# A change to a kernel

A Trainium2 kernel in raw Bass. Each change is traced through the code before it is run; then its result is given, and at the end why.

## The inputs

From the reference program:

~~~python
D_MODEL = 1024
BATCH = 1
SEQ = 512
DEPTH = 2
N_MIXERS = 2
N_LRU = (DEPTH + 1) // 2
N_FOX = DEPTH // 2
D_RNN = D_MODEL
LRU_BLOCKS = 16
LRU_BLOCK_DIM = D_RNN // LRU_BLOCKS
CONV_WIDTH = 4
LRU_C = 8.0
N_HEADS = 16
HEAD_DIM = D_MODEL // N_HEADS
Q_BLOCK = 128
D_FF = 4 * D_MODEL
EPS = 1e-6
NEG_INF = -1e30
N_A = DEPTH // 2
N_B = DEPTH - N_A
HEAD_DIM_2 = 64
N_HEADS_2 = D_MODEL // HEAD_DIM_2
N_META = 16
BLOCK = 128
PAD = BLOCK - N_META
D_DECAY_LORA = max(32, int(round(1.8 * D_MODEL ** 0.5 / 32)) * 32)
D_AAA_LORA = max(32, int(round(1.8 * D_MODEL ** 0.5 / 32)) * 32)
D_MV_LORA = max(32, int(round(1.3 * D_MODEL ** 0.5 / 32)) * 32)
D_GATE_LORA = max(32, int(round(0.6 * D_MODEL ** 0.8 / 32)) * 32)
D_FF_2 = int(math.ceil(8 * D_MODEL / 3 / 256)) * 256
CONV_WIDTH_2 = 3
GN_EPS = 64e-5
RMS_EPS = 1e-6
_drawn_inputs = setup_inputs
def setup_inputs(seed=0):
    out = dict(first_inputs(seed))
    for name, value in second_inputs(seed + 1).items():
        if name != "x":
            out[name + "_2"] = value
    return out
def setup_inputs(seed=0):
    import zlib
    import numpy as np
    out = dict(_drawn_inputs(seed))
    spreads = {}
    factors = {'mix_norm': 3.589,
     'lru_b_r': 4.889,
     'lru_b_i': 3.22,
     'fox_q_gain': 8.0,
     'fox_k_gain': 8.0,
     'norm_mix_g_2': 5.287,
     'norm_ffn_g_2': 5.079,
     'ffn_conv_b_2': 24.083,
     'rw_w1_2': 8.0,
     'rw_w2_2': 8.0,
     'rw_a0_2': 4.724,
     'rw_a1_2': 4.767,
     'rw_a2_2': 4.781,
     'rw_lnx_g_2': 64.0,
     'rw_lnx_b_2': 64.0,
     'kv_norm_g_2': 29.882,
     'final_norm_g_2': 8.089,
     'rw_kk_2': 2.825}
    for name, (base, spread) in spreads.items():
        noise = np.random.default_rng([zlib.crc32(name.encode()), seed]).standard_normal(out[name].shape)
        drawn = base * np.exp(spread * noise) if base else spread * noise
        out[name] = __import__('jax').numpy.asarray(drawn.astype(out[name].dtype))
    for name, factor in factors.items():
        out[name] = (out[name] * factor).astype(out[name].dtype)
    return out
~~~

## The kernel

This version passes the check below. Parts that the changes do not touch are left out, as marked.

~~~python
from contextlib import ExitStack
import concourse.bass as bass
from concourse import mybir
F32 = mybir.dt.float32
ALU = mybir.AluOpType
ACT = mybir.ActivationFunctionType
AX = mybir.AxisListType.X
P = 128
D = 1024
KT = D // P
SEQ = 512
META = 16
TOK = SEQ + META
HEADS = 16
HD = 64
EPS = 1e-6
GN_EPS = 64e-5
NEG = -1e30
# ... lines 19 to 27 left out
NB = 4
# ... lines 29 to 33 left out
        self.base = {}
    def add(self, name, readers):
        self.base[name] = len(self.readers)
# ... lines 37 to 41 left out
        self.units = []
        self.base = {}
    def add(self, name, units):
        self.base[name] = len(self.units)
# ... lines 46 to 52 left out
def plan_product(k, name, src, cols, readers, kc=None):
    rows = src.shape[0]
# ... lines 55 to 57 left out
    for c0, c1 in cols:
# ... lines 59 to 70 left out
    units, done = [], k.psum.base[name]
# ... lines 72 to 96 left out
def product(pe, k, name, rhs, ready, after=None, width=None):
    rows, nk, kc, groups = k.products[name]
    g = k.psum.base[name]
    u = k.weights.base[name]
    first = True
# ... lines 102 to 130 left out
        first = False
# ... lines 132 to 149 left out
        self.sem, self.base = sem, base
# ... lines 151 to 158 left out
def plan_seven(k, name, src, pairs, row0=0, nk=None, s1_apart=True):
# ... lines 160 to 168 left out
    rows = src[row0 * P:(row0 + nk) * P, :]
    units = []
    for n, (c1, c2) in enumerate(pairs):
# ... lines 172 to 185 left out
    pairs, nk, whole, norm = k.sevens[name]
# ... lines 187 to 195 left out
def product_seven(pe, k, name, X, S, T, hw, ready, summed, turned=False, ahead=None, apart=False, before=None, within=None):
    pairs, nk, whole, norm = k.sevens[name]
# ... lines 198 to 288 left out
def combine(dve, k, name, n, t, u, hw, add, before=None, middle=None, late=None, early=None):
    before = before or (lambda e, q, w: None)
# ... lines 291 to 324 left out
        self.sem, self.each, self.base = sem, each, each * before
# ... lines 326 to 338 left out
        before, k.n_quarters = k.n_quarters, k.n_quarters + len(columns)
# ... lines 340 to 347 left out
        units = []
# ... lines 349 to 718 left out
def build(nc, A, out):
# ... lines 720 to 723 left out
    k.psum, k.weights, k.products, k.n_used = Psum(), Weights(), {}, 0
    with ExitStack() as ctx:
        def sb(name, shape):
            return ctx.enter_context(nc.sbuf_tensor(name, shape, F32))
        def sem(name):
            return ctx.enter_context(nc.semaphore(name))
        k.sem = sem
        k.pp = [ctx.enter_context(nc.psum_tensor(f"pp{i}", [P, 2, 512], F32)) for i in range(NB)]
        k.bank = [k.pp[i // 2][:, i % 2, :] for i in range(8)]
# ... lines 733 to 736 left out
        k.mask_le = sb("mask_le", [P, P])
        k.mask_lt = sb("mask_lt", [P, P])
        k.par = sb("par", [P, 5 * P])
        k.small = sb("small", [P, 64])
        k.sq = sb("sq", [P, 3, TOK])
# ... lines 742 to 753 left out
        def work(at, *shape):
            n = 1
            for s in shape:
                n *= s
            assert at + n <= k.NW, (at, n, k.NW)
            v = k.arena[:, k.w0 + at:k.w0 + at + n]
            if len(shape) == 2:
                v = v.rearrange("p (a b) -> p a b", a=shape[0])
            if len(shape) == 3:
                v = v.rearrange("p (a b c) -> p a b c", a=shape[0], b=shape[1])
            return v
        k.work = work
# ... lines 766 to 773 left out
        k.made = sem("constants_made")
        k.masks = sem("chunk_masks_made")
# ... lines 776 to 781 stand in the diff
        k.h_ready = sem("h_ready")
        k.step = sem("dve_step")
# ... lines 784 to 798 left out
        def _(sp):
            load_inputs(sp, k)
            sp.wait_ge(k.made, 1)
# ... lines 802 to 809 left out
        def _(pool):
# ... lines 811 to 815 left out
        def _(pe):
# ... lines 817 to 820 left out
        def _(act):
# ... lines 822 to 827 left out
        def _(dve):
# ... lines 829 to 832 left out
def link(dve, k, ins):
    k.n_step += 1
    ins.then_inc(k.step, 1)
    dve.wait_ge(k.step, k.n_step)
def param_rows(A):
    rows = []
# ... lines 839 to 863 left out
    at, k.col, copies = 0, {}, []
# ... lines 865 to 882 left out
def pcol(k, name, t=0):
    return k.par[:, k.col[name] + t:k.col[name] + t + 1]
# ... lines 885 to 887 left out
def load_rows(eng, k, copies):
    for c in copies:
        landed = k.rows_landed if c[0] == 0 else k.rest_landed
        if len(c) == 4:
            t, r, m, src = c
            eng.dma_start(k.prow[r:r + m, t, :], src).then_inc(landed, 16)
        else:
            t, r, m, src, h = c
            eng.dma_start(k.prow[r:r + 1, t, h * HD:(h + 1) * HD], src).then_inc(landed, 16)
def first_rows(k):
    return sum(c[0] == 0 for c in k.param_copies)
def load_inputs(sp, k):
    for t in range(4):
        sp.dma_start(k.xrow[:, t, :], k.A["x"][0, t * P:(t + 1) * P, :]).then_inc(k.x_landed[t], 16)
    sp.dma_start(k.mrow[0:META, :], k.A["meta_tokens_2"]).then_inc(k.loaded, 16)
def load_later_inputs(sp, k):
    sp.wait_ge(k.made, WRI_CLEARED)
    for j, name in enumerate(("lru_w_r", "lru_w_i")):
        for h in range(2):
            sp.dma_start(k.wri[h * HD:(h + 1) * HD, j, :, h * HD:(h + 1) * HD],
                         k.A[name][0].rearrange("(f h) d e -> h d f e", h=2)[h]).then_inc(k.wri_loaded, 16)
    load_rows(sp, k, k.param_copies[first_rows(k):])
    sp.dma_start(k.small[0:HEADS, 48:49], k.A["fox_b_f"].rearrange("a n -> n a")).then_inc(k.rest_landed, 16)
# ... lines 911 to 916 stand in the diff
            free = k.weights.units[u - RING][1]
            if isinstance(free[0], str):
                sp.wait_ge(k.full if free[0] == "full" else k.used, free[1])
            else:
                for count, n, i in free:
                    count.wait(sp, n, i)
        for p0, p1, t0, t1, w, src in copies:
            sp.dma_start(k.ring[p0:p1, u % RING, t0:t1, 0:w], src).then_inc(k.w_landed[u % RING], 16)
def make_constants(pool, k):
# ... lines 926 to 933 left out
    pool.memset(k.mask_le[:, :], 0.0).then_inc(k.made, 1)
    pool.memset(k.mask_lt[:, :], 0.0).then_inc(k.made, 1)
    pool.memset(k.small[:, 40:41], EPS).then_inc(k.made, 1)
    pool.memset(k.small[:, 41:42], GN_EPS).then_inc(k.made, 1)
# ... lines 938 to 943 left out
    for h in range(2):
        pool.wait_ge(k.made, 13 + h)
        pool.memset(k.pair[h * HD:(h + 1) * HD, h * HD:(h + 1) * HD], 1.0).then_inc(k.made, 1)
# ... lines 947 to 965 left out
        def keep(at, op, base, pattern, row, fill=0.0):
# ... lines 967 to 1030 left out
        mm = pe.transpose(k.pp[g % NB][:, 0, (t - 1) * P:t * P], k.prow[:, t, :], k.ident[:, :])
# ... lines 1032 to 1041 left out
        mm = pe.matmul(k.pp[g % NB][:, h, 0:hw], k.ones[:, :], k.sq[:, 1, h * hw:(h + 1) * hw], start=False, stop=True)
# ... lines 1043 to 1047 left out
        mm = pe.transpose(k.pp[g % NB][0:b - a, t // 4, t % 4 * P:(t % 4 + 1) * P], k.rs[:, a:b], k.ident[:, :])
# ... lines 1049 to 1069 left out
def root(act, k, name):
    g, hw = k.psum.base[name], k.norms[name][1]
    filled(act, k, g)
    freed(k, g, act.activation(halves(k.rs[:, 0:2 * hw]), k.pp[g % NB][:, :, 0:hw], ACT.Sqrt, bias=k.small[:, 40:41],
                               scale=1.0 / D))
def stage_scale(k, gains, t0, outs=None, square=False, late=False, last=False):
# ... lines 1076 to 1083 left out
    src = k.x_before = list(k.x_ready)
# ... lines 1085 to 1087 left out
    def scale(e, f):
# ... lines 1089 to 1133 left out
def h_tile(k, t0, src=None):
    src = src if src is not None else k.h[:, :, 1:TOK + 1]
# ... lines 1136 to 1163 left out
def plan_pairs(k, name, scaled):
    k.x_name, k.x_ready = name, []
    for n in range(2):
        second = (k.x_written, k.n_x + 1)
        first = (k.x_written, k.n_x + 2) if scaled else seventh(k, name, n, THREE)
# ... lines 1169 to 1229 left out
    xb, xc, r, i, T, gate = k.xb, k.xc, k.lr, k.li, k.lT, k.lgate
    made, lam_s, conv, ix_s, ta, m2_s, ms_s, gelu, y_s = (k.sem("lru_" + n) for n in (
        "pad", "lam", "conv_ready", "ix_ready", "exp_ready", "m2_ready", "m_ready", "gelu_ready", "y_ready"))
# ... lines 1233 to 1261 left out
        e.activation(le, la, ACT.Exp, scale=-1.0).then_inc(lam_s, 1)
        e.wait_ge(lam_s, 2)
        e.activation(la, le, ACT.Ln, bias=1.0).then_inc(lam_s, 1)
# ... lines 1265 to 1354 left out
def stage_mlp(k, l):
    t0, hw = META, SEQ // 2
    hb = k.h_base
    NF = FF // P
    NU, NQ, KU, KD = 2, 3, KT // 2, NF // 4
# ... lines 1360 to 1363 left out
    at = NF * SEQ
# ... lines 1365 to 1386 left out
    def pe(e):
# ... lines 1388 to 1406 left out
        product_seven(e, k, downs[0], hid_a, Sd, Td, hw, ready_a, down_s, apart=True,
                      ahead={TWO: lambda: q.left(e, NQ - 1, 1), SEVEN: lambda: q.left(e, NQ - 1, 2),
# ... lines 1409 to 1412 left out
    def pairs(p):
# ... lines 1414 to 1422 left out
        return e.activation(block(n, i, h), tiled(bank), ACT.Relu, scale=sign)
# ... lines 1424 to 1442 left out
    def dve(e):
        def up_add(n):
            def add(e, q, w, y, op, g):
                f = pair_tile(q, n)
                ins = e.tensor_tensor(hid[:, f:f + 2, q[1] * hw:(q[1] + 1) * hw], w, y, op)
# ... lines 1448 to 1472 left out
        for name, sums in zip(downs, (down_s, down_sb)):
            for n in range(2):
                final = l == 1 and name == downs[1] and n == 1
                before, add = residual_adds(k, name, n, t0, hw, product, last=name == downs[1],
                                            first=k.x_first_half if final else None)
# ... lines 1478 to 1493 left out
def plan_tokens(k, name, src, cols, spans, readers):
    n = (len(spans) + 1) // 2
    units, groups = [], list(range(cols[0], cols[1], GW))
# ... lines 1497 to 1519 left out
def read_tokens(k, name, eng, me, v, scales):
    groups, spans, n = k.products[name]
    g = k.psum.base[name]
    for c in range(len(groups)):
        for j in range(0, len(spans), 2):
            if k.psum.readers[g] == me:
                filled(eng, k, g)
                for h, (a, b) in enumerate(spans[j:j + 2]):
                    m = b - a
                    o, i, by = v[0:m, j + h, c * GW:(c + 1) * GW], k.pp[g % NB][0:m, h, 0:GW], scales[0:m, j + h:j + h + 1]
# ... lines 1530 to 1535 left out
def stage_fox(k):
# ... lines 1537 to 1540 left out
    NQ = D // GW
# ... lines 1542 to 1550 left out
    k.psum.add(f"fox_sum{NQ - 1}", ["act"] * 4)
    plan_seven(k, "fox_v1", w_in, [(2 * D + 3 * GW, 2 * D + 2 * GW)])
    last_tile = len(k.psum.readers)
    plan_seven(k, "fox_out", w_out, [(2 * n * GW + GW, 2 * n * GW) for n in range(2)])
# ... lines 1555 to 1562 stand in the diff
    sq = o[:, 4:8, :]
    tq, uq = (k.sq[:, 2, 0:SEQ].rearrange("p (j n) -> p j n", j=2), o[:, 3, :].rearrange("p (j n) -> p j n", j=2))
    pT = k.work(at, 3, NC)
# ... lines 1566 to 1583 stand in the diff
    at_v = 2 * KT * 2 * SEQ
    Sq = [k.work(at_v + i * KH * GW, KH, GW) for i in range(3)]
    Sv = [raw[:, 0:2, :].rearrange("p a b -> p (a b)").rearrange("p (t n) -> p t n", t=KH),
          o[:, 0:2, :].rearrange("p a b -> p (a b)").rearrange("p (t n) -> p t n", t=KH),
          raw[:, 2:4, :].rearrange("p a b -> p (a b)").rearrange("p (t n) -> p t n", t=KH)]
    Tq = T + [k.work(at_v + 3 * KH * GW, KH, hw)]
# ... lines 1590 to 1596 stand in the diff
    scaled_s, root_s = k.sem("fox_raw_scaled"), k.sem("fox_head_root")
    def first_sums(e):
# ... lines 1599 to 1605 left out
    def pe(e):
        product(e, k, "fox_f", h_tile(k, t0), h_wait(e, k, hb))
        def sums(n):
            for j in range(4):
                t, g = 4 * n + j, k.psum.base[f"fox_sum{n}"] + j
                take(e, k, g)
                e.wait_ge(raw_s, t + 1)
# ... lines 1613 to 1624 left out
        e.wait_ge(diff_s, 1)
        product_seven(e, k, "fox_v0", X, Sv, T, hw, lambda i, kk: None, vsum_s[0], turned=True)
        sums(NQ - 1)
# ... lines 1628 to 1670 stand in the diff
                values((n - 4) // 2)
        def ready_out(i, kk):
            if i in (ONE, TWO):
                e.wait_ge(o_s, 2 * kk + i + 1 if start_early else KT)
            elif i in NEEDS:
                oin_s.wait(e, NEEDS[i])
        product_seven(e, k, "fox_out", o, So, T, hw, ready_out, osum_s)
    def act(e):
        e.preload_act_table_set("natural_log_exp_and_others")
        was_read(e, k, k.psum.base["fox_f"])
        e.activation(az[0:HEADS, :], zf[0:HEADS, :], ACT.Abs, bias=k.small[0:HEADS, 48:49]).then_inc(f_s, 1)
        e.activation(zf[0:HEADS, :], zf[0:HEADS, :], ACT.Identity, bias=k.small[0:HEADS, 48:49]).then_inc(f_s, 1)
        e.wait_ge(f_s, 2)
        e.activation(az[0:HEADS, :], az[0:HEADS, :], ACT.Exp, scale=-1.0).then_inc(f_s, 1)
        e.wait_ge(f_s, 3)
        e.activation(az[0:HEADS, :], az[0:HEADS, :], ACT.Ln, bias=1.0).then_inc(f_s, 1)
        def roots(n):
            for j in range(4):
# ... lines 1689 to 1692 left out
                freed(k, g, e.activation(halves(rsq[:, t % 2, 0:SEQ]), k.pp[g % NB][:, :, 0:hw], ACT.Ln,
                                         bias=k.small[:, 40:41], scale=1.0 / HD))
# ... lines 1695 to 1710 stand in the diff
                t = 4 * n + j
                e.wait_ge(scaled_s, 2 * n + j // 2 + 1)
                if n:
                    filled(e, k, k.psum.base[f"fox_sum{n - 1}"] + j)
                e.activation(sq[:, t % 4, :], raw[:, t % 8, :], ACT.Square).then_inc(raw_s, 1)
        was_read(e, k, k.psum.base["fox_roots"])
        def v_scaled(n):
            for q, i in (((0, 0), TWO), ((1, 0), FOUR), ((1, 1), None), ((0, 1), THREE)):
                if i is None:
                    e.wait_ge(v_raw, n + 1)
                else:
                    was_read(e, k, seventh(k, f"fox_v{n}", 0, i))
                for t in (2 * q[1], 2 * q[1] + 1):
                    part = v[:, t, v_col(n, q):v_col(n, q) + GW]
                    e.activation(part, part, ACT.Copy, scale=k.small[:, 50 + t:51 + t]).then_inc(v_s, 1)
        was_read(e, k, seventh(k, f"fox_qk{NQ - 1}", 0, THREE))
        keep_first(e, k, "fox_v0", 0, tq, hw)
        v_scaled(0)
        roots(NQ - 1)
        was_read(e, k, seventh(k, "fox_v0", 0, THREE))
# ... lines 1731 to 1750 stand in the diff
            if 0 <= n - 2 < HEADS:
                copies(n - 2)
        e.wait_ge(o_s, KT)
        for n in range(2):
            keep_first(e, k, "fox_out", n, to, hw)
    def dve(e):
        g = k.psum.base["fox_f"]
        filled(e, k, g)
        freed(k, g, e.tensor_tensor(halves(zf[0:HEADS, :]), k.pp[g % NB][0:HEADS, :, 0:hw], halves(k.rs[0:HEADS, 0:SEQ]), ALU.mult))
        def decay():
            e.wait_ge(f_s, 4)
            link(e, k, e.tensor_scalar(zf[0:HEADS, :], zf[0:HEADS, :], -1.0, 0.0, ALU.mult, ALU.max))
# ... lines 1763 to 1769 stand in the diff
                f = (4 * n + (0 if quarter[0] else 2)) % 8
                out = raw[:, f:f + 2, quarter[1] * hw:(quarter[1] + 1) * hw]
                ins = e.tensor_tensor(out, w, y, op)
# ... lines 1773 to 1777 left out
                ins = e.tensor_tensor(out, out, by_token(k, quarter, hw), ALU.mult)
# ... lines 1779 to 1781 left out
        def v_add(n):
            def add(e, quarter, w, y, op, g):
                t, c = 2 * quarter[1], v_col(n, quarter)
                ins = e.tensor_tensor(v[:, t:t + 2, c:c + GW], w, y, op)
                if g is None:
                    ins.then_inc(v_raw, 1)
# ... lines 1788 to 1796 left out
                    weight_sums(e, k, "fox_v0", 0, Sv, vsum_s[0], 0)
            return f
# ... lines 1799 to 1815 stand in the diff
            combine(e, k, f"fox_qk{n}", 0, tq, uq, hw, raw_add(n), middle=next_weights(n))
            if n + 1 < NQ:
                filled(e, k, seventh(k, f"fox_qk{n}", 0, THREE))
                weight_sums(e, k, f"fox_qk{n + 1}", 0, Sq, qsum_s[n + 1], 1)
            if n == 0:
                decay()
# ... lines 1822 to 1828 stand in the diff
            weight_sums(e, k, "fox_v1", 0, Sv, vsum_s[1], 0)
        combine(e, k, "fox_v0", 0, tq, uq, hw, v_add(0), middle=next_v)
        filled(e, k, seventh(k, "fox_v0", 0, THREE))
        weight_sums(e, k, "fox_v1", 0, Sv, vsum_s[1], 1)
# ... lines 1833 to 1856 stand in the diff
            if 0 <= n - 1 < HEADS:
                scale(n - 1)
            if n >= 5 and n % 2:
                outs((n - 5) // 2)
        e.wait_ge(o_s, KT)
# ... lines 1862 to 1866 left out
        for n in range(2):
            before, add = residual_adds(k, "fox_out", n, t0, hw)
            combine(e, k, "fox_out", n, to, uo, hw, add, before,
                    middle=(lambda e: weight_sums(e, k, "fox_out", 1, So, osum_s, 0)) if n == 0 else None,
                    late=(lambda e: weight_sums(e, k, "fox_out", 1, So, osum_s, 1)) if n == 0 else None)
# ... lines 1872 to 1892 stand in the diff
DECAY = 0.6065306597126334
TAIL = 32
def stage_rwkv_project(k):
# ... lines 1896 to 1898 left out
    src = k.x_before = list(k.x_ready)
# ... lines 1900 to 1929 left out
    KU = KT // 2
# ... lines 1931 to 1951 left out
    v_s = k.sem("rw_v_ready")
# ... lines 1953 to 2103 left out
    def act(e):
# ... lines 2105 to 2107 left out
        def roots(half):
            g = half_tile[half]
            e.wait_ge(half_sum, half + 1)
            e.activation(rsn[:, SPAN[half]], k.pp[g % NB][:, half, 0:hw], ACT.Ln, bias=k.small[:, 40:41],
                         scale=1.0 / D).then_inc(rooted, 1)
# ... lines 2113 to 2354 left out
def stage_rwkv_chunks(k):
# ... lines 2356 to 2364 left out
    at = 0
# ... lines 2366 to 2382 left out
    at = k.h0
# ... lines 2384 to 2391 left out
    A_, K_, V_, R_, B_ = range(5)
    a = k.rw_s
    def cols(i, f, c, before=0, n=CH):
# ... lines 2395 to 2399 left out
    bank = [k.bank[2 * (k.rw_bonus[f] % NB) + i] for f in (6, 7, 5, 4) for i in range(2)]
# ... lines 2401 to 2408 left out
    def narrow(b, at=0):
# ... lines 2410 to 2728 left out
    def pool(e):
# ... lines 2730 to 2741 left out
        def masked(dst, i, b):
            shape = [P, KT, CH // (2 * b), b]
            mask = upper_half(k.cm[:, i:i + 1, :], b).to_broadcast(shape)
# ... lines 2745 to 2784 left out
def stage_rwkv_out(k):
# ... lines 2786 to 2808 left out
    KH = KT // 2
    o_s, t_s = weight_steps(k, 2), input_steps(k, 4 * KH)
    at_t = 3 * KT * TOK
    T = [k.work(at_t + i * KH * hw, KH, hw) for i in range(3)]
    t, u_ = (k.work(at_t + 3 * KH * hw + i * 2 * hw, 2, hw) for i in range(2))
    rs = k.work(KT * TOK, 4, TOK)
    sq = k.work(KT * TOK + 4 * TOK, 4, TOK)
# ... lines 2816 to 2818 left out
    def pe(e):
# ... lines 2820 to 2826 left out
        def gate(u):
# ... lines 2828 to 2856 left out
    def act(e):
# ... lines 2858 to 2868 left out
        for u in range(NG):
            for f in (2 * u, 2 * u + 1):
# ... lines 2871 to 2874 left out
                freed(k, g, e.activation(halves(rs[:, f % 4, :]), k.pp[g % NB][:, :, 0:hw], ACT.Ln, bias=k.small[:, 41:42],
                                         scale=1.0 / HD))
# ... lines 2877 to 2908 left out
def stage_ffn(k, l):
# ... lines 2910 to 2913 left out
    NF = FF2 // P
    NU = FF2 // GW
# ... lines 2916 to 2919 left out
    KU, KD = KT // 2, NF // 2
    at = 0
# ... lines 2922 to 2931 left out
    td, ud = t[:, :, 0:hd], u[:, :, 0:hd]
    Td = [k.work(free + i * KD * hd, KD, hd) for i in range(3)]
# ... lines 2934 to 2941 stand in the diff
    sum_pairs(k, hb, X, Tu, hw, tu_s)
    k.first_sums[norm] = lambda e: [weight_sums(e, k, up, 0, Su, up_s, i) for i in range(2)]
    def slot(n, gate, j):
        return 4 * (n % 2) + (0 if gate else 2) + j
    def channel(n, gate, j):
        return 2 * n + j + (0 if gate else NF)
    def pe(e):
# ... lines 2949 to 2953 left out
        def ready_down(i, kk):
            if i in (ONE, TWO):
                e.wait_ge(hid_s, 2 * kk + i + 1)
# ... lines 2957 to 2960 left out
    def act(e):
        def taps(n, gate):
            e.wait_ge(second if gate else first, n + 1)
            for j in range(2):
                if n >= 2:
                    e.wait_ge(hid_s, 2 * (n - 2) + j + 1)
                i, f = slot(n, gate, j), channel(n, gate, j)
                e.activation(cv[:, i, :], ub[:, i, 0:N_OUT], ACT.Identity, scale=pcol(k, f"ffn_w{l}0", f),
                             bias=pcol(k, f"ffn_b{l}", f)).then_inc(tap, 1)
        keep_first(e, k, up, 0, t, hw)
        root(e, k, norm)
        for n in range(NU):
            taps(n, True)
            taps(n, False)
# ... lines 2975 to 2981 stand in the diff
        for n in range(2):
            keep_first(e, k, down, n, td, hd)
    def dve(e):
        if lead:
            e.wait_ge(pad, 1)
        def store(n):
            def add(e, q, w, y, op, g):
                i = slot(n, q[0], 0)
                o = ub[:, i:i + 2, lead + q[1] * hw:lead + (q[1] + 1) * hw]
                ins = e.tensor_tensor(o, w, y, op)
# ... lines 2992 to 2996 left out
                ins = e.tensor_tensor(o, o, by_token(k, q, hw), ALU.mult)
                if q[1]:
                    ins.then_inc(second if q[0] else first, 1)
            return add
# ... lines 3001 to 3007 stand in the diff
                e.scalar_tensor_tensor(o, ub[:, i, 2:N_OUT + 2], pcol(k, f"ffn_w{l}2", f), o, ALU.mult, ALU.add).then_inc(conv, 1)
        for n in range(NU):
            combine(e, k, up, n, t, u, hw, store(n),
                    middle=(lambda e: weight_sums(e, k, up, n + 1, Su, up_s, 0)) if n + 1 < NU else None)
# ... lines 3012 to 3016 left out
        e.wait_ge(hid_s, NF)
# ... lines 3018 to 3027 left out
    def pool(e):
        for g in before_stage:
            was_read(e, k, g)
        if lead:
# ... lines 3032 to 3039 stand in the diff
    return Stage(pe, act, dve, pool)
def product_tail(pe, k, name, first, stationary):
    g, u = k.psum.base[name], k.weights.base[first]
    pe.wait_ge(k.w_landed[(u + 2) % RING], k.weights.landed(u + 2))
    pe.wait_ge(k.w_landed[(u + 3) % RING], k.weights.landed(u + 3))
# ... lines 3045 to 3054 left out
def stage_stick(k):
# ... lines 3056 to 3067 left out
        k.weights.units[unit] = (k.weights.units[unit][0], ("full", k.psum.base["sb_v_tail"] + 1))
# ... lines 3069 to 3073 left out
    KH = KT // 2
    KP = 5 * P
    NL, NH = 416, 928
    at = KT * TOK
    q = k.work(at, KT, TOK); at += KT * TOK
    Sv = [k.work(at + i * KH * GW, KH, GW) for i in range(4)]; at += KT * TOK
    kT = k.work(at, KT, KP); at += KT * KP
# ... lines 3081 to 3084 left out
    T = [k.work(at - KT * TOK + i * KH * hw, KH, hw) for i in range(4)]
# ... lines 3086 to 3101 left out
    sp = hflat[:, 0:2 * (NL + NH)].rearrange("p (s n) -> p s n", s=2)
# ... lines 3103 to 3117 left out
    v_added, v_s = k.sem("sb_v_added"), k.sem("sb_v_scaled")
# ... lines 3119 to 3127 left out
    z_s, e_s, ln_s, sp_s, part_s, carry_s, tri_s, w_s, o_full, o_s, zm_s, trim_s, wm_s, masked_s = (k.sem("sb_" + n) for n in (
# ... lines 3129 to 3131 left out
    before = list(k.x_before)
# ... lines 3133 to 3141 left out
    def pe(e):
# ... lines 3143 to 3158 left out
        def score(u, i):
            n, parts = u // 2, HIGH if u % 2 else LOW
            c, b, t0, t1 = parts[i]
            r = slice(n % 2 * HD, (n % 2 + 1) * HD)
            key = b * P if b < 4 else TOK - TAIL - n // 4 * TAIL
            mm = e.matmul(zcols(u)[:, c:c + t1 - t0], kT[r, n // 2, key:key + P], q[r, n // 2, t0:t1],
                          start=c % 512 == 0, stop=False, skip_group_check=True)
            if i == len(parts) - 1:
                mm.then_inc(zh_s if u % 2 else z_s, 1)
        def scores(u):
            for i in range(5 if u % 2 else 3):
                score(u, i)
# ... lines 3171 to 3183 left out
        def less_twice(z, c, t):
            return e.matmul(z[:, c:c + 288].rearrange("p (a n) -> p a n", a=2)[:, :, 128:144], nones[:, :],
                            t.rearrange("p (a n) -> p a n", a=1).to_broadcast([P, 2, 16]), start=False, stop=True,
                            skip_group_check=True)
# ... lines 3188 to 3224 left out
        product_seven(e, k, "sb_v1", Xv, Sv, Tv, 2 * P, lambda i, kk: None, v_sums[1], turned=True,
                      ahead={FIVE: first_scores, THREE: second_scores})
# ... lines 3227 to 3239 left out
        for n in range(HEADS):
# ... lines 3241 to 3254 left out
            if n == 0:
                e.wait_ge(zm_s, 2)
                e.matmul(ob[0:META, 0:2 * P], ntri[0:META, 0:META], sM[0:META, :], start=False, stop=True,
                         skip_group_check=True).then_inc(trim_s, 1)
# ... lines 3259 to 3265 left out
    def act(e):
# ... lines 3267 to 3278 left out
        def v_scaled(n, part, i):
# ... lines 3280 to 3336 left out
    def dve(e):
        def q_add(n):
            def add(e, quarter, w, y, op, g):
                f, cols = pair_tile(quarter, n), slice(LAST0 + quarter[1] * hq, LAST0 + (quarter[1] + 1) * hq)
                ins = e.tensor_tensor(product_, w, y, op)
# ... lines 3342 to 3349 left out
        def k_add(n):
            def add(e, quarter, w, y, op, g):
                f = pair_tile(quarter, n)
                out = kT[:, f:f + 2, quarter[1] * hw:(quarter[1] + 1) * hw]
                ins = e.tensor_tensor(out, w, y, op)
# ... lines 3355 to 3361 left out
        def v_add(n):
            def add(e, quarter, w, y, op, g):
                t, c = 2 * quarter[1], v_col(n, quarter)
                ins = e.tensor_tensor(v[:, t:t + 2, c:c + GW], w, y, op)
# ... lines 3366 to 3450 left out
    def pool(e):
# ... lines 3452 to 3467 left out
        for n in range(HEADS):
            e.wait_ge(sp_s, 2 * n + 2)
            s = sp[:, n % 2, NL:NL + NH]
            c1, c2 = carry[:, n % 2, 0, :], carry[:, n % 2, 1, :]
# ... lines 3472 to 3479 left out
def stage_store(k):
# ... lines 3481 to 3485 left out
    by = k.small[:, 50:54]
    src = list(k.x_ready)
# ... lines 3488 to 3529 left out
    def dve(e):
        if norm:
            was_read(e, k, k.psum.base["out_sums"])
            e.reciprocal(by, by).then_inc(rooted, 1)
# ... lines 3534 to 3547 left out
def plan(k):
    k.n_norm = k.n_h = 0
# ... lines 3550 to 3556 stand in the diff
    k.xc = k.work(at, KT, SEQ); at += KT * SEQ
    k.lr = k.work(at, KT, SEQ); at += KT * SEQ
    k.li = k.work(at, KT, SEQ); at += KT * SEQ
    k.lT = k.work(at, KT, SEQ); at += KT * SEQ
# ... lines 3561 to 3612 left out
~~~

## The check

Each version is built for the chip and then run in the instruction-level simulator with its race detector on. The run must end, and the outputs must be finite and agree with the reference within bounds. A version can fail by a data race, a semaphore race, a deadlock, NaN or inf, wrong values, a read of memory that it has not written, or a refusal by the build. The simulator fills memory that was never written with NaN and refuses most reads of bytes that still belong to an earlier tile.

## Change 1, to the kernel above

~~~diff
--- before.py
+++ after.py
@@ -776,6 +776,7 @@
         k.sq_ready = sem("sq_ready")
         k.mlp_up_ready = sem("mlp_up_ready")
         k.mlp_relu = sem("mlp_relu_ready")
+        k.ffn_tap, k.ffn_conv, k.ffn_silu = (sem("ffn_" + n) for n in ("tap_ready", "conv_ready", "silu_ready"))
         k.sq_added = sem("sq_added")
         k.kvn_ready = sem("kvn_ready")
         k.centred = sem("centre_made")
@@ -911,6 +912,8 @@
 def load_weights(sp, k, first, last):
     for u in range(first, last):
         copies, _ = k.weights.units[u]
+        if u in k.ahead:
+            k.ahead[u](sp)
         if u in k.hold:
             sp.wait_ge(k.hold[u][0], k.hold[u][1])
         if u >= RING:
@@ -1555,8 +1558,10 @@
     KH = KT // 2
     NC = 10 * P
     at = 0
-    q = k.work(at, KT, 2, SEQ); at += KT * 2 * SEQ
-    kT = k.work(at, KT, 2, SEQ); at += KT * 2 * SEQ
+    q = k.work(at, KT, SEQ); at += KT * SEQ
+    bias = [k.work(at + i * 4 * SEQ, 4, SEQ) for i in range(2)]; at += KT * SEQ
+    kT = k.work(at, KT, SEQ); at += KT * SEQ
+    bias += [k.work(at + i * 4 * SEQ, 4, SEQ) for i in range(2)]; at += KT * SEQ
     v = k.work(at, 4, D); at += 4 * D
     o = k.work(at, KT, SEQ); at += KT * SEQ
     raw = k.work(at, 8, SEQ)
@@ -1566,18 +1571,21 @@
     pr = k.arena[:, k.h0:k.h0 + 3 * NC].rearrange("p (s n) -> p s n", s=3)
     zf, az, c = o[:, 0, :], o[:, 1, :], o[:, 2, :]
     nm, tot, rt = k.rs[:, 0:64], k.rs[:, 64:128], k.rs[:, 128:192]
-    rsq, causal = k.sq, k.sq[:, 0, 0:SEQ]
-    zero, f_s, c_s, c_put, raw_s, qk_s = (k.sem("fox_" + n) for n in (
-        "q_zeroed", "f_logit", "decay_ready", "decay_put", "raw_ready", "qk_ready"))
-    s_full, p_s, t_full, o_full, e_s, pt_s, max_s, o_s = (k.sem("att_" + n) for n in (
-        "scores", "p_ready", "turned", "o_full", "exp_done", "pt_ready", "max_ready", "o_read"))
-    blocks = ((3, 0, 0, 0), (2, 1, 0, 512), (0, 1, 3 * P, 896), (1, 2, 0, 1024))
-    turns = ((3, ((0, 0), (0, 1), (0, 2), (0, 3)), 0, 512),
-             (4, ((1, 1), (1, 2), (1, 3), (3, 3)), 512, 1024),
-             (5, ((2, 2), (2, 3)), 1024, 1280))
+    rsq, late_c = k.sq, k.sq[:, 1, 0:SEQ]
+    zero, f_s, c_s, raw_s, qk_s, masked_s = (k.sem("fox_" + n) for n in (
+        "h_zeroed", "f_logit", "decay_ready", "raw_ready", "qk_ready", "bias_masked"))
+    bias_put = [k.sem(f"fox_bias_put{i}") for i in range(2)]
+    s_full = [k.sem(f"att_scores{p}") for p in range(2)]
+    p_s, t_full, o_full, e_s, pt_s, max_s, o_s = (k.sem("att_" + n) for n in (
+        "p_ready", "turned", "o_full", "exp_done", "pt_ready", "max_ready", "o_read"))
+    BLOCKS = (((1, 2, 0), (3, 0, 0), (2, 1, 0), (0, 1, 3 * P)), ((3, 3, 0), (2, 4, 0), (0, 4, 3 * P), (1, 2, 2 * P)))
+    ISSUE = ((0, 0), (1, 0), (0, 1), (1, 1), (0, 2), (1, 2), (1, 3), (0, 3))
+    turns = ((((0, 0), (0, 1), (0, 2), (0, 3)), 0, 512),
+             (((1, 1), (1, 2), (1, 3), (3, 3)), 512, 1024),
+             (((2, 2), (2, 3)), 1024, 1280))
     put = {0: 0, 1: 512, 3: 896, 2: 1024}
-    at_p = {i: c0 for i, bank, b0, c0 in blocks}
-    start_early = k.psum.base["fox_out"] % NB < 2
+    at_p = {3: 0, 2: 512, 0: 896, 1: 1024}
+    start_early = k.psum.base["fox_out"] % NB in (0, 3)
     T = [k.ring[:, 0:KH, KT + i, 0:hw] for i in range(3)]
     So = [k.work(i * KH * GW, KH, GW) for i in range(3)]
     to, uo = (k.work(3 * KH * GW + i * 2 * hw, 2, hw) for i in range(2))
@@ -1590,7 +1598,7 @@
     X = k.h[:, :, 1 + t0:1 + TOK]
     qsum_s, qin_s = [weight_steps(k, 1) for n in range(NQ)], input_steps(k, 4)
     vsum_s = [weight_steps(k, 1) for n in range(2)]
-    v_raw, v_s, diff_s, causal_s = (k.sem("fox_" + n) for n in ("v_added", "v_scaled", "difference_kept", "causal_made"))
+    v_raw, v_s, diff_s, causal_s = (k.sem("fox_" + n) for n in ("v_added", "v_scaled", "difference_kept", "decay_kept"))
     def v_col(n, quarter):
         return (2 * n + (0 if quarter[0] else 1)) * GW
     osum_s, oin_s = weight_steps(k, 2), input_steps(k, 4)
@@ -1628,43 +1636,44 @@
         product_seven(e, k, "fox_v1", X, Sv, T, hw, lambda i, kk: None, vsum_s[1], turned=True)
         for g in range(last_tile - NB, last_tile):
             was_read(e, k, g)
-        e.wait_ge(qk_s, 3 * KT)
-        e.wait_ge(c_put, 32)
-        def scores(n):
-            for j, (i, bank, b0, c0) in enumerate(blocks):
+        e.wait_ge(qk_s, 2 * KT)
+        def scores(f):
+            for p, j in ISSUE:
+                i, bank, b0 = BLOCKS[p][j]
                 K_ = (i + 1) * P
-                if n:
-                    e.wait_ge(e_s, 4 * (n - 1) + (1, 3, 3, 4)[j])
-                b = k.bank[bank][:, b0:b0 + K_]
-                mm = e.matmul(b, q[:, n // 2, n % 2, i * P:K_], kT[:, n // 2, n % 2, 0:K_], start=b0 == 0, stop=True,
-                              skip_group_check=True)
-                if j != 1:
-                    mm.then_inc(s_full, 1)
+                if f:
+                    e.wait_ge(e_s, 4 * (2 * f - 2 + p) + j + 1)
+                if p and i == 1:
+                    e.wait_ge(s_full[0], 4 * f + 1)
+                r = slice(p * HD, (p + 1) * HD)
+                e.matmul(k.bank[bank][:, b0:b0 + K_], q[r, f, i * P:K_], kT[r, f, 0:K_], start=True, stop=True,
+                         skip_group_check=True).then_inc(s_full[p], 1)
         def turn(n):
             e.wait_ge(p_s, 4 * n + 4)
-            for j, (bank, pairs, c0, c1) in enumerate(turns):
-                if n:
-                    e.wait_ge(pt_s, 3 * (n - 1) + j + 1)
+            for j, (pairs, c0, c1) in enumerate(turns):
+                m = 3 * n + j
+                if m >= 2:
+                    e.wait_ge(pt_s, m - 1)
                 for d, (kb, i) in enumerate(pairs):
-                    mm = e.transpose(k.bank[bank][:, d * P:(d + 1) * P],
+                    mm = e.transpose(k.bank[6 + m % 2][:, d * P:(d + 1) * P],
                                      pr[:, n % 3, at_p[i] + kb * P:at_p[i] + (kb + 1) * P], k.ident[:, :])
                 mm.then_inc(t_full, 1)
         def values(f):
             e.wait_ge(pt_s, 3 * (2 * f + 2))
             if f == 0:
                 e.wait_ge(v_s, 16)
-            if f >= 2:
-                e.wait_ge(o_s, f - 1)
+            if f:
+                e.wait_ge(o_s, f)
             for kb in range(4):
                 for p in range(2):
                     h = 2 * f + p
-                    mm = e.matmul(k.bank[6 + f % 2][p * HD:(p + 1) * HD, kb * P:SEQ], v[:, kb, h * HD:(h + 1) * HD],
+                    mm = e.matmul(k.bank[5][p * HD:(p + 1) * HD, kb * P:SEQ], v[:, kb, h * HD:(h + 1) * HD],
                                   pT[:, h % 3, put[kb]:put[kb] + SEQ - kb * P], start=kb == 0, stop=kb == 3,
                                   skip_group_check=True)
             mm.then_inc(o_full, 1)
         for n in range(HEADS + 4):
-            if n < HEADS:
-                scores(n)
+            if n < HEADS and n % 2 == 0:
+                scores(n // 2)
             if 0 <= n - 2 < HEADS:
                 turn(n - 2)
             if n >= 4 and n % 2 == 0:
@@ -1695,16 +1704,11 @@
                 was_read(e, k, g)
                 e.activation(rsq[:, t % 2, 0:SEQ], rsq[:, t % 2, 0:SEQ], ACT.Exp, scale=-0.5).then_inc(root_s, 1)
         def need(e, t):
-            e.wait_ge(qk_s, t + 1 if t < KT else KT + 2 * (t - KT + 1))
+            e.wait_ge(qk_s, t + 1)
         for n in range(NQ):
             if n:
                 was_read(e, k, seventh(k, f"fox_qk{n - 1}", 0, THREE))
             keep_first(e, k, f"fox_qk{n}", 0, tq, hw)
-            if n == 2:
-                e.wait_ge(c_s, 1)
-                e.wait_ge(zero, 4)
-                for p in range(2):
-                    e.dma_start(kT[(1 - p) * HD:(1 - p) * HD + 1, :, p, :], c[p:HEADS:2, :]).then_inc(c_put, 16)
             if n:
                 roots(n - 1)
             for j in range(4):
@@ -1731,20 +1735,20 @@
         keep_first(e, k, "fox_v1", 0, tq, hw)
         v_scaled(1)
         def exps(n):
-            for j, (i, bank, b0, c0) in enumerate(blocks):
-                K_ = (i + 1) * P
-                e.wait_ge(max_s, 3 * n + bank + 1)
+            for j, (i, bank, b0) in enumerate(BLOCKS[n % 2]):
+                K_, c0 = (i + 1) * P, at_p[i]
+                e.wait_ge(max_s, 4 * n + j + 1)
                 if n >= 3:
                     e.wait_ge(t_full, 3 * (n - 2))
                 e.activation(pr[:, n % 3, c0:c0 + K_], k.bank[bank][:, b0:b0 + K_], ACT.Exp, scale=-1.0,
                              bias=nm[:, 4 * n + j:4 * n + j + 1], accum_out=tot[:, 4 * n + j:4 * n + j + 1]).then_inc(e_s, 1)
         def copies(n):
-            for j, (bank, pairs, c0, c1) in enumerate(turns):
+            for j, (pairs, c0, c1) in enumerate(turns):
                 e.wait_ge(t_full, 3 * n + j + 1)
                 if n >= 3:
                     e.wait_ge(o_full, (n - 3) // 2 + 1)
-                e.copy(pT[:, n % 3, c0:c1], k.bank[bank][:, 0:c1 - c0]).then_inc(pt_s, 1)
-        e.wait_ge(qk_s, 3 * KT)
+                e.copy(pT[:, n % 3, c0:c1], k.bank[6 + (3 * n + j) % 2][:, 0:c1 - c0]).then_inc(pt_s, 1)
+        e.wait_ge(qk_s, 2 * KT)
         for n in range(HEADS + 2):
             if n < HEADS:
                 exps(n)
@@ -1763,7 +1767,6 @@
             link(e, k, e.tensor_tensor(zf[0:HEADS, :], zf[0:HEADS, :], az[0:HEADS, :], ALU.add))
             link(e, k, e.memset(az[0:HEADS, :], 1.0))
             e.tensor_tensor_scan(c[0:HEADS, :], az[0:HEADS, :], zf[0:HEADS, :], 0.0, ALU.mult, ALU.add).then_inc(c_s, 1)
-            e.wait_ge(zero, 4)
             link(e, k, e.tensor_scalar(k.small[:, 42:43], pcol(k, "fox_q_gain"), HD ** -0.5, None, ALU.mult))
         def raw_add(n):
             def add(e, quarter, w, y, op, g):
@@ -1799,17 +1802,8 @@
         def normed(n):
             for t in range(4 * n, 4 * n + 4):
                 e.wait_ge(root_s, t + 1)
-                if t < KT:
-                    op0 = e.scalar_tensor_tensor(q[0:HD, t, 0, :], raw[0:HD, t % 8, :], k.small[0:HD, 42:43],
-                                                 rsq[0:HD, t % 2, 0:SEQ], ALU.mult, ALU.mult)
-                    link(e, k, op0)
-                    e.scalar_tensor_tensor(q[HD:P, t, 1, :], raw[HD:P, t % 8, :], k.small[HD:P, 42:43],
-                                           rsq[HD:P, t % 2, 0:SEQ], ALU.mult, ALU.mult).then_inc(qk_s, 1)
-                else:
-                    for p in range(2):
-                        rows = slice(p * HD, (p + 1) * HD)
-                        e.scalar_tensor_tensor(kT[rows, t - KT, p, :], raw[rows, t % 8, :], pcol(k, "fox_k_gain")[rows, :],
-                                               rsq[rows, t % 2, 0:SEQ], ALU.mult, ALU.mult).then_inc(qk_s, 1)
+                o_, by = (q[:, t, :], k.small[:, 42:43]) if t < KT else (kT[:, t - KT, :], pcol(k, "fox_k_gain"))
+                e.scalar_tensor_tensor(o_, raw[:, t % 8, :], by, rsq[:, t % 2, 0:SEQ], ALU.mult, ALU.mult).then_inc(qk_s, 1)
         for n in range(NQ):
             if n >= 2:
                 e.wait_ge(qk_s, 4 * (n - 1))
@@ -1822,7 +1816,7 @@
             else:
                 normed(n - 1)
         keep_roots(e, k, "fox_roots", rspans)
-        e.wait_ge(qk_s, 2 * KT)
+        e.wait_ge(qk_s, 4 * (NQ - 1))
         weight_sums(e, k, "fox_v0", 0, Sv, vsum_s[0], 1)
         def next_v(e):
             filled(e, k, seventh(k, "fox_v0", 0, SIX))
@@ -1833,24 +1827,21 @@
         normed(NQ - 1)
         combine(e, k, "fox_v1", 0, tq, uq, hw, v_add(1))
         def maxima(n):
-            for j, (i, bank, b0, c0) in enumerate(blocks):
-                e.wait_ge(s_full, 3 * n + bank + 1)
+            e.wait_ge(masked_s, n + 1)
+            for j, (i, bank, b0) in enumerate(BLOCKS[n % 2]):
+                e.wait_ge(s_full[n % 2], 4 * (n // 2) + j + 1)
                 b = k.bank[bank][:, b0:b0 + (i + 1) * P]
-                op = e.tensor_tensor_reduce(b, b, causal[:, (3 - i) * P:4 * P], scale=-1.0, scalar=-NEG, op0=ALU.add, op1=ALU.min,
-                                            accum_out=nm[:, 4 * n + j:4 * n + j + 1])
-                if j != 1:
-                    op.then_inc(max_s, 1)
+                e.tensor_tensor_reduce(b, b, bias[n % 4][:, i, (3 - i) * P:4 * P], scale=-1.0, scalar=-NEG, op0=ALU.add,
+                                       op1=ALU.min, accum_out=nm[:, 4 * n + j:4 * n + j + 1]).then_inc(max_s, 1)
         def scale(n):
             e.wait_ge(e_s, 4 * n + 4)
             link(e, k, e.reciprocal(rt[:, 4 * n:4 * n + 4], tot[:, 4 * n:4 * n + 4]))
-            for j, (i, bank, b0, c0) in enumerate(blocks):
-                p = pr[:, n % 3, c0:c0 + (i + 1) * P]
+            for j, (i, bank, b0) in enumerate(BLOCKS[n % 2]):
+                p = pr[:, n % 3, at_p[i]:at_p[i] + (i + 1) * P]
                 e.tensor_scalar(p, p, rt[:, 4 * n + j:4 * n + j + 1], None, ALU.mult).then_inc(p_s, 1)
         def outs(f):
             e.wait_ge(o_full, f + 1)
-            e.tensor_copy(o[:, f, :], k.bank[6 + f % 2]).then_inc(o_s, 1)
-        e.wait_ge(c_put, 32)
-        e.wait_ge(causal_s, 2)
+            e.tensor_copy(o[:, f, :], k.bank[5]).then_inc(o_s, 1)
         for n in range(HEADS + 5):
             if n < HEADS:
                 maxima(n)
@@ -1872,21 +1863,42 @@
     def pool(e):
         for g in x_before:
             was_read(e, k, g)
-        e.memset(q, 0.0).then_inc(zero, 1)
-        e.memset(kT, 0.0).then_inc(zero, 1)
-        for p in range(2):
-            r = (1 - p) * HD
-            e.wait_ge(zero, 2 + p)
-            e.memset(q[r:r + 1, :, p, :], 1.0).then_inc(zero, 1)
         filled(e, k, k.psum.base["fox_f"])
         qin_s.wait(e, 1)
         e.tensor_copy(in_place(X, T, 0, KH, hw), Tq[3]).then_inc(diff_s, 1)
-        e.wait_ge(qk_s, 3 * KT)
-        e.memset(causal[:, 0:3 * P], 0.0).then_inc(causal_s, 1)
-        e.tensor_copy(causal[:, 3 * P:4 * P], k.mask_le[:, :]).then_inc(causal_s, 1)
+        def mask(n):
+            e.wait_ge(bias_put[n % 2], 64 * (n // 2 + 1))
+            ends = bias[n % 4][:, :, 3 * P:4 * P]
+            e.tensor_tensor(ends, ends, k.mask_le[:, :].rearrange("p (o n) -> p o n", o=1).to_broadcast([P, 4, P]),
+                            ALU.add).then_inc(masked_s, 1)
+        for n in range(4):
+            mask(n)
+        e.wait_ge(qk_s, 2 * KT)
+        e.tensor_copy(late_c[0:HEADS, :], c[0:HEADS, :]).then_inc(causal_s, 1)
+        for n in range(4, HEADS):
+            mask(n)
         e.wait_ge(t_full, 3 * HEADS)
         e.memset(k.h[:, :, 0:1], 0.0).then_inc(zero, 1)
-        e.wait_ge(zero, 5)
+        e.wait_ge(zero, 1)
+    def spread(sp, n):
+        src = c if n < 4 else late_c
+        if n >= 4:
+            sp.wait_ge(max_s, 4 * (n - 3))
+        if n >= 2:
+            sp.wait_ge(masked_s, n - 1)
+        for i in range(4):
+            K_ = (i + 1) * P
+            sp.dma_start(bias[n % 4][:, i, 4 * P - K_:4 * P], src[n:n + 1, 0:K_].to_broadcast([P, K_])).then_inc(bias_put[n % 2], 16)
+    def spread_first(sp):
+        sp.wait_ge(c_s, 1)
+        for n in range(4):
+            spread(sp, n)
+    def spread_rest(sp):
+        sp.wait_ge(causal_s, 1)
+        for n in range(4, HEADS):
+            spread(sp, n)
+    k.ahead[k.weights.base["fox_out"]] = spread_first
+    k.ahead[len(k.weights.units)] = spread_rest
     x_before = list(k.x_before)
     plan_pairs(k, "fox_out", False)
     return Stage(pe, act, dve, pool)
@@ -2934,8 +2946,9 @@
     Sd = [None, k.work(free + 3 * KD * hd, KD, GW), k.work(free + 3 * KD * hd + KD * GW, KD, GW)]
     X = k.h[:, :, 1 + t0:TOK + 1]
     pad = k.sem("ffn_pad") if lead else None
-    second, first, tap, conv, silu, hid_s = (k.sem(f"ffn{l}_" + n) for n in (
-        "second_ready", "first_ready", "tap_ready", "conv_ready", "silu_ready", "hidden_ready"))
+    second, first, hid_s = (k.sem(f"ffn{l}_" + n) for n in ("second_ready", "first_ready", "hidden_ready"))
+    tap, conv, silu = k.ffn_tap, k.ffn_conv, k.ffn_silu
+    L4, L2 = 4 * NU * l, 2 * NU * l
     up_s, down_s = weight_steps(k, NU), weight_steps(k, 2)
     tu_s, td_s = input_steps(k, 4 * KU), input_steps(k, 4)
     before_stage = list(k.x_before)
@@ -2975,7 +2988,7 @@
             if n + 1 < NU:
                 keep_first(e, k, up, n + 1, t, hw)
             for j in range(2):
-                e.wait_ge(conv, 4 * n + j + 1)
+                e.wait_ge(conv, L4 + 4 * n + j + 1)
                 c = cv[:, slot(n, True, j), :]
                 e.activation(c, c, ACT.Silu).then_inc(silu, 1)
         was_read(e, k, seventh(k, up, NU - 1, THREE))
@@ -3001,7 +3014,7 @@
         def taps(n, gate):
             for j in range(2):
                 i, f = slot(n, gate, j), channel(n, gate, j)
-                e.wait_ge(tap, 4 * n + (0 if gate else 2) + j + 1)
+                e.wait_ge(tap, L4 + 4 * n + (0 if gate else 2) + j + 1)
                 e.wait_ge(second if gate else first, n + 1)
                 o = cv[:, i, :]
                 link(e, k, e.scalar_tensor_tensor(o, ub[:, i, 1:N_OUT + 1], pcol(k, f"ffn_w{l}1", f), o, ALU.mult, ALU.add))
@@ -3032,8 +3045,8 @@
             e.memset(ub[:, :, 0:lead], 0.0).then_inc(pad, 1)
         for n in range(NU):
             for j in range(2):
-                e.wait_ge(silu, 2 * n + j + 1)
-                e.wait_ge(conv, 4 * n + 2 + j + 1)
+                e.wait_ge(silu, L2 + 2 * n + j + 1)
+                e.wait_ge(conv, L4 + 4 * n + 2 + j + 1)
                 e.tensor_tensor(hid[:, 2 * n + j, :], cv[:, slot(n, True, j), :], cv[:, slot(n, False, j), :],
                                 ALU.mult).then_inc(hid_s, 1)
     plan_pairs(k, down, False)
@@ -3550,7 +3563,7 @@
     k.norm_due, k.norm_in, k.norms, k.norm_order, k.after_tile = None, {}, {}, {}, {}
     k.sevens, k.first_sums, k.n_x, k.n_weight_sums, k.n_input_sums = {}, {}, 0, 0, 0
     k.n_quarters = k.n_quarter_inputs = 0
-    k.hold = {}
+    k.hold, k.ahead = {}, {}
     plan_params(k)
     at = 0
     k.xb = k.work(at, KT, SEQ + 4); at += KT * (SEQ + 4)
~~~

### Trace

1. Hunks in order.
- Build: three shared semaphores `ffn_tap`, `ffn_conv`, `ffn_silu`.
- `load_weights`: hook `k.ahead[u](sp)`, run before the hold and ring waits.
- Fox layout: `q` and `kT` lose the zero-padded pair dimension; four `bias` buffers take the space. `late_c` is `k.sq[:,1]`. New are `masked_s`, `bias_put[2]` and `s_full[2]`. `BLOCKS`, `ISSUE` and `turns` are redrawn, and `start_early` tests (0,3).
- PE: `scores(f)` issues two heads over banks 0-4, turns use banks 6 and 7, values use bank 5.
- ACT: the DMA of `c` into `kT` is gone; exps and copies use the new banks.
- DVE: `normed` writes 128 rows; `maxima` adds `bias`, one `max_s` per block; outs read bank 5.
- Pool: memsets removed; `mask` and the `late_c` copy added. SP: `spread`.
- FFN: waits offset by `L4`, `L2`. Plan: `k.ahead = {}`.

2. FFN counts. Each layer makes 4*NU tap increments (two gates, two j, NU trips), 4*NU conv and 2*NU silu. `L4 = 4*NU*l` and `L2 = 2*NU*l` match for l = 0 and 1. Closed. Semaphore number: +3 shared, -6 from the two layers if both run, +2 for `bias_put`, +1 for `s_full`, with `c_put` exchanged for `masked_s`: no growth.

3. Layout. `q` occupies 0..4096, bias 0 and 1 4096..8192, `kT` 8192..12288, bias 2 and 3 12288..16384. `at_v = 2*KT*2*SEQ` is 16384, so nothing moves after it. `So` takes 3072 and `to`, `uo` 1024, ending at 4096, within `q`. Closed.

4. Values. Formerly the extra row (1 in q, c in k) added c[key] to the score. Now `spread` puts c[n, 0:K_] at columns 512-K_..512 of row i, and `maxima` reads `(3-i)*P:4*P`, the same K_ columns. `mask` adds `mask_le` on the last 128, the diagonal block. K=64 rows `r` contract the right head. The arithmetic agrees.

5. Are the bias buffers ordered? `spread(n)` waits `masked_s >= n-1`, so mask(n-2) has passed its full count before the same-parity semaphore is raised again; mask(n) waits 64*(n//2+1) and each spread gives 4*16. For n=4: `max_s >= 4`, so head 0's maxima are done before bias[0] is rewritten. For n=15: `max_s >= 48`, head 11 done. This obeys the rule in the Trainium skill's DMA page that only the full count means landed.

6. Is `c` alive? It is `o[:,2,:]`. outs(2) overwrites it after heads 4 and 5, whose maxima need `masked_s >= 5`, and Pool issues mask(4) only after the `late_c` copy; mask(4) needs a spread that waited `causal_s`. `late_c` overwrites rsq slot 1 after `qk_s >= 16`, when t=15 has been read. Closed.

7. Does SP deadlock? `spread_first` waits `c_s`, raised after combine(0) and needing nothing from fox_out. `spread_rest` sits before the first unit after fox_out, ahead of its ring wait. Whether all fox_out units fit the ring without consuming fox_out depends on `RING`, which is left out; no verdict rests there.

8. Does the PE/ACT/DVE pipeline cycle? scores(1) needs `e_s` up to 8, from exps(0) and exps(1), fed by scores(0). turn m waits `pt_s >= m-1`, the copy of m-2 in the same bank. values(f) waits `o_s >= f`, given by outs(f-1) at DVE trip 2f+3, which needs scores(f+1), issued at PE trip 2f+2, before values(f) at 2f+4. No cycle. The last pair f=7 follows the same pattern.

9. Banks of the score blocks. Even head: bank 2 columns 0..256, bank 0, bank 1 columns 0..384, bank 1 columns 384..512. Odd head: bank 3, bank 4 columns 0..384, bank 4 columns 384..512, bank 2 columns 256..512. Can two engines be in one bank? Head 0, j=2: `(0,2)` raises `s_full[0]` to 3 and maxima j=2 may start on bank 1. PE then issues (1,2), (1,3), (0,3), and (0,3) writes bank 1 columns 384..512. At f=0 it has no wait on DVE. DVE access and PE write in bank 1 are unordered. The old code raised no count on j=1, so that bank 1 was handed over only after both its blocks.

10. Same question between DVE and ACT. maxima j=2 raises `max_s` to 3; exps j=2 waits `max_s >= 3` and reads bank 1 columns 0..384. DVE goes straight on to j=3, reading and writing bank 1 columns 384..512. No wait separates them. The old `if j != 1` kept `max_s` back until both were done. All 128 partitions are involved, so every quadrant coincides. For odd heads, bank 4 has the same pair at j=1 and j=2. The PSUM page states that two engines in one bank and quadrant collide even on disjoint columns, reads included.

11. Reuse. scores(1) (0,0) writes bank 2 columns 0..256 after `e_s >= 1`. Head 1's block in bank 2 columns 256..512 is read by DVE and ACT later, at max count 8. No wait covers it, so PE can write bank 2 while DVE or ACT works there. The old wait list (1, 3, 3, 4) covered whole banks. The new `if p and i == 1` wait only orders the two row tiles within one f.

12. Other places: values write column tiles of bank 5 with all rows and wait for `o_s`; turns alternate banks 6 and 7 with ACT alone reading them. Both are clean.

13. Weighing. Bytes are disjoint and ordered by block everywhere, the values are right, and the added DMA chain closes. What stays open is the bank-level hand-over in banks 1, 2 and 4. It is met from heads 0 and 1 on, with DVE and ACT on bank 1 being close to certain in time, since exps j=2 is released exactly as DVE begins j=3. The forecast is a PSUM bank conflict reported as a data race. The remaining doubt is whether the detector judges by bank or by bytes.

Verdict before the run: it fails with a data race (chance of passing: 39 in 100).

### Result

The version was refused by the build.

~~~text
ValueError: Cannot broadcast partition dimension for SBTensorHandle or PSumTensorHandle
  line 806, in _: load_weights(sp, k, RING, len(k.weights.units))
  line 916, in load_weights: k.ahead[u](sp)
  line 1895, in spread_first: spread(sp, n)
  line 1891, in spread: sp.dma_start(bias[n % 4][:, i, 4 * P - K_:4 * P], src[n:n + 1, 0:K_].to_broadcast([P, K_])).then_inc(bias_put[n % 2], 16)
~~~

## Trying a fix

The message names the `sp.dma_start` in `spread` (its line 1891), reached from `spread(sp, n)` in `spread_first` (1895) through the hook `k.ahead[u](sp)` (916) that `load_weights` gained. The source `src[n:n + 1, 0:K_]` is one SBUF partition; `to_broadcast([P, K_])` asks dim 0, the partition, to grow from 1 to 128, which the build refuses. The first call, n = 0 and i = 0, already asks for [128, 128] from [1, 128]. The change's new line sets it off. A repair can repeat the row along a free dimension and leave dim 0 at 1: a view [1, P, K_]. `spread_rest` uses the same line, so one edit mends both sources. The other new broadcast, of `mask_le`, keeps P partitions.

~~~diff
--- before.py
+++ after.py
@@ -1889,5 +1889,6 @@
         for i in range(4):
             K_ = (i + 1) * P
-            sp.dma_start(bias[n % 4][:, i, 4 * P - K_:4 * P], src[n:n + 1, 0:K_].to_broadcast([P, K_])).then_inc(bias_put[n % 2], 16)
+            row = src[n:n + 1, 0:K_].rearrange("p (o k) -> p o k", o=1).to_broadcast([1, P, K_])
+            sp.dma_start(bias[n % 4][:, i, 4 * P - K_:4 * P], row).then_inc(bias_put[n % 2], 16)
     def spread_first(sp):
         sp.wait_ge(c_s, 1)
~~~

The source now keeps one partition and repeats in the free dimension, as the broadcast of `mask_le` does. It holds P * K_ elements in the order of the [P, K_] destination. The passing kernel copied [KT, SEQ] into [1, KT, SEQ], so an extra unit dimension should be accepted. Counts of 64 per spread stay. The main risk is the hand-over of banks 1, 2 and 4 in steps 9 to 11, which the build error hid. Chance of passing: 57 in 100.

The patched version failed with a data race.

~~~text
PsumBankConflict: PSUM bank conflict (core 0): PE WRITE(pp1) and the earlier DVE WRITE(pp1) both use PSUM bank 2, partitions 0-31, and nothing orders them: the earlier instruction is DVE instruction #579 and engine PE is only synchronized with DVE instructions through #578. Two engines may not access one 2048-byte PSUM bank within the same 32-partition quadrant at the same time, reads included and whether or not their bytes overlap (here partitions 0-127 on DVE and 0-127 on PE): the bank is one single-ported RAM per partition and the hardware does not arbitrate. On trn2 the NEFF runs to completion and NRT reports TRAINIUM_NC_ERROR_TYPE_PSUM_COLLISION (NRT_EXEC_COMPLETED_WITH_ERR, code 1004), a colliding read can return corrupted data and a colliding Activation or DVE write is mostly dropped; measured for every pairing of a PE write, an Activation read or write and a DVE read or write in one block, clean across quadrants and across banks. Order the two with a semaphore wait, or put them on different banks. (neuron-cc's scheduler fences such pairs, in a pass concourse does not run; Til
~~~

### A second try, on top of the first

The first fault is gone: the broadcast builds, and a fault it hid shows. PE writes bank 2 unordered with DVE #579; PE is ordered only through #578. The message is cut at "Til". Consecutive numbers fit head 0's first maximum, likely: at f = 0 `(0,0)` and `(1,3)` both use bank 2, and `maxima` starts on the count of `(0,0)`, while `(1,3)` waits only for `s_full[0]`. The new per-block counts set it off; `ISSUE` and `BLOCKS` share bank 2 across the pair. Steps 9 to 11 found the same slip elsewhere: bank 1 between DVE and PE, banks 1 and 4 between DVE and ACT, and bank 2 at `scores(1)`. A repair must hand over whole banks. Because bank 2 joins both heads, PE, DVE and ACT have to pass the pair on complete.

~~~diff
--- before.py
+++ after.py
@@ -1639,9 +1639,9 @@
         e.wait_ge(qk_s, 2 * KT)
         def scores(f):
+            if f:
+                e.wait_ge(e_s, 8 * f)
             for p, j in ISSUE:
                 i, bank, b0 = BLOCKS[p][j]
                 K_ = (i + 1) * P
-                if f:
-                    e.wait_ge(e_s, 4 * (2 * f - 2 + p) + j + 1)
                 if p and i == 1:
                     e.wait_ge(s_full[0], 4 * f + 1)
@@ -1738,5 +1738,5 @@
             for j, (i, bank, b0) in enumerate(BLOCKS[n % 2]):
                 K_, c0 = (i + 1) * P, at_p[i]
-                e.wait_ge(max_s, 4 * n + j + 1)
+                e.wait_ge(max_s, 8 * (n // 2) + 8)
                 if n >= 3:
                     e.wait_ge(t_full, 3 * (n - 2))
@@ -1829,6 +1829,7 @@
         def maxima(n):
             e.wait_ge(masked_s, n + 1)
+            for p in range(2):
+                e.wait_ge(s_full[p], 4 * (n // 2) + 4)
             for j, (i, bank, b0) in enumerate(BLOCKS[n % 2]):
-                e.wait_ge(s_full[n % 2], 4 * (n // 2) + j + 1)
                 b = k.bank[bank][:, b0:b0 + (i + 1) * P]
                 e.tensor_tensor_reduce(b, b, bias[n % 4][:, i, (3 - i) * P:4 * P], scale=-1.0, scalar=-NEG, op0=ALU.add,
~~~

Each pair now passes whole from PE (4 counts per `s_full`) to DVE (8 `max_s`) to ACT (8 `e_s`) and back, so no score bank has two engines. No cycle appears: `exps(2f)` needs `maxima(2f+1)`, which stands before `scale(2f)` on DVE, and `scores(f+1)` already needed count 8f + 8. Banks 5, 6 and 7 keep their waits. Open are the left-out `RING`, on which SP's progress to `spread_rest` rests, and the spread DMAs' values. Chance of passing: 74 in 100.

The patched version passed the check.

The run confirms both mends together under the check, not on a chip. The patch cures the faults but adds more order than needed. "PE, DVE and ACT have to pass the pair on complete" is false: banks 0 and 3 hold one block each, and bank 2 joins only `(0,0)` and `(1,3)`. Lost is the change's per-block hand-over. Tying #579 to head 0's first maximum is an inference from the consecutive numbers: lines that would fix the numbering of the DVE's instructions are left out.

## Why change 1 failed

Two rules decide the case. The build's message bars widening the partition dimension of an on-chip handle; the Trainium skill's DMA page lets a source repeat, so a free dimension may carry the copies. Its PSUM page gives the second, on which the first try's run stopped: no two engines in one bank and quadrant at the same time. Before the change, the DMA of `c` into `kT` moved each row once, and banks 0 to 2 passed whole between engines.

On a chip. The build refuses this version, so no program exists and nothing reaches a chip.

The trace in hindsight. Step 4 took the broken line as working: "`spread` puts c[n, 0:K_] at columns 512-K_..512 of row i". It checked columns and did not ask how one SBUF partition becomes 128. Step 5 then counted semaphores, rightly, for DMAs that could not be built, and step 13 held that the added DMA chain closes and forecast a data race where the build refused. The printed code gave the cue: `c` is a view of `o`, which is on chip, and the printed `to_broadcast` of `mask_le` widens a free dimension.

Steps 9 to 11 were right about banks 1, 2 and 4, a second fault that the first hid. The first try's run stopped on bank 2; banks 1 and 4 follow from the printed code, and no run reported them. Step 13's doubt is settled: the detector judges by bank and quadrant, not by bytes. Step 11 saw bank 2 only at `scores(1)` and overlooked the slip inside each pair, from f = 0 on: `(1,3)` can be written while the even head's block of the same pair is in use there, since for that block PE waits on its own `s_full[0]`, not on DVE or ACT. Step 10 missed bank 2 too: `maxima(1)` at j=3 works there with no wait on `exps(0)` at j=0. The patched version orders all these banks by passing each pair of heads whole.

To carry over. When a change adds a DMA that replicates one row over partitions, check which memory the source is in: this builder refuses `to_broadcast` over the partition dimension of an SBUF or PSUM tensor, while a view that keeps one partition and repeats the row along a free dimension passes. And when counts are split per block, check that the waits still keep any two engines from being in one PSUM bank and quadrant at the same time.
